# One step of a state-space layer and an attention layer with norms

A Trainium2 kernel in Tile, and a series of changes to it. Each change is traced through the code, then its result is given.

The kernel carries 512 sequence positions and eight samples of four positions through a gated state-space layer, a key/value projection and an attention layer with a gated output projection. Weights and activations of the large projections are split into high and low `F32R` parts, and each of their products is three matmul passes summed in PSUM. In the last phase a driver loop resumes 49 `attend`, `sample` and `combine` generators in stages, and between stages `run` advances a `filler` generator that yields after every matmul of the query, gate and output projections. The query and gate projections work on pairs of weight tiles with seven half-size products per pair. Large tiles share the 13 slots of `slab`, PSUM tiles use the tags `pj` and `ss`, semaphore waits follow from tile accesses and slot releases, and `pin` and `hold` keep chosen instructions in program order.

## The inputs

The reference program's inputs, by name, type and shape:

~~~text
x_prompt: float32 [1, 512, 1024]
x_sample: float32 [8, 4, 1024]
state_ssm: float32 [1, 8, 32, 64, 128]
state_conv: float32 [1, 8, 3, 3072]
cache_kv: float32 [8, 1024, 2, 8, 128]
a_norm: float32 [1, 1024]
a_w_in: float32 [1, 1024, 5152]
a_conv_w: float32 [1, 4, 3072]
a_conv_b: float32 [1, 3072]
a_dt_bias: float32 [1, 32]
a_A_log: float32 [1, 32]
a_D: float32 [1, 32]
a_gate_norm: float32 [1, 2048]
a_w_out: float32 [1, 2048, 1024]
rel_bias: float32 [32, 24]
kv_norm: float32 [1024]
w_kv: float32 [1024, 2048]
b_norm: float32 [1, 1024]
b_w_in: float32 [1, 1024, 4096]
b_w_out: float32 [1, 1024, 1024]
final_norm: float32 [1024]
~~~

## The kernel

This version passes the check below. Parts that the changes do not touch are left out, as marked.

~~~python
import math
from contextlib import ExitStack
import numpy as np
import concourse.bacc as bacc
import concourse.bass as bass
import concourse.tile as tile
from concourse import mybir
from concourse._compat import with_exitstack
from concourse.masks import make_identity
F32 = mybir.dt.float32
F32R = mybir.dt.float32r
AF = mybir.ActivationFunctionType
ALU = mybir.AluOpType
AX = mybir.AxisListType
D = 1024
SEQ = 512
NB = 8
TS = 4
T = SEQ + NB * TS
HA = 256
HB = T - HA
KD = D // 128
NH = 32
HP = 64
NG = 4
NST = 128
INNER = 2048
CONV = 3072
NCT = CONV // 128
ATH = 8
PAST = 1024
NU = 640
SK = NU + TS
V0N = 32 * 63
V1N = 160
VN = V0N + 2 * V1N
EPS = 1e-5
NEG = -1e30
SLAB = 13
Z_AT = {1: range(2, 4), 2: range(4, 6), 3: range(6, 16)}
IN_ORDER = []
# ... lines 42 to 46 left out
OCN, SKIP = 2, 1
POOL_A = (0, 1, 2, 3)
POOL_B = (0, 1, 2)
PRO, OFF, PACE = 9, 8, (57, 62, 64, 44)
LA, FA, FB = 2, 12, 12
TH = T // 2
PE_ = SEQ - TH
def _bucket(dist):
    n = np.maximum(dist, 0)
    nf = np.maximum(n, 1).astype(np.float32)
    large = 16 + (np.log(nf / np.float32(16.0)) / np.float32(math.log(2048 / 16)) * np.float32(16.0)).astype(np.int32)
    return np.where(n < 16, n, np.minimum(large, 31))
def _one_hot(dist, valid):
    oh = np.zeros((33, dist.size), np.float32)
    d = np.where(valid, dist, 0).reshape(-1)
    v = valid.reshape(-1)
    col = np.arange(d.size)
    oh[_bucket(d)[v], col[v]] = 1.0
    oh[32, col[~v]] = 1.0
    return oh
def _union():
    low = np.arange(512)
    return np.concatenate([low[low % 16 < TS], np.arange(512, PAST)])
# ... lines 70 to 114 left out
):
# ... lines 116 to 118 left out
    def pin(ins):
        if pinned[0]:
            tc.keep_in_program_order(ins)
    hold = tc.keep_in_program_order
    def mm(*a, **k):
        pin(nc.tensor.matmul(*a, **k))
    def transpose(*a):
        pin(nc.tensor.transpose(*a))
    const = ctx.enter_context(tc.tile_pool(name="const", bufs=1))
    slab = ctx.enter_context(tc.tile_pool(name="slab", bufs=SLAB))
    wpool = ctx.enter_context(tc.tile_pool(name="wpool", bufs=2))
    psum = ctx.enter_context(tc.tile_pool(name="psum", bufs=1, space=bass.MemoryType.PSUM))
    dram = ctx.enter_context(tc.tile_pool(name="dram", bufs=1, space=bass.MemoryType.DRAM))
    def half(name, dt=F32, shape=(128, 4, T)):
        return slab.tile(list(shape), dt, name=name, tag="s")
    def pj(name, cols=512):
        return psum.tile([128, cols], F32, name=name, tag="pj", bufs=3)
    def pss(name, shape=(128, 512)):
        return psum.tile(list(shape), F32, name=name, tag="ss", bufs=5)
    def f32(ap):
        return ap.bitcast(F32)
# ... lines 140 to 142 left out
    gn = const.tile([128, 56], F32, name="gn")
    dma(gn, gains)
    g_a, g_gate, g_kv, g_b, g_f = gn[:, 0:8], gn[:, 8:24], gn[:, 24:32], gn[:, 32:40], gn[:, 40:48]
    ident = const.tile([128, 128], F32, name="ident")
    make_identity(nc, ident)
    ones = const.tile([128, 128], F32, name="ones")
    nc.vector.memset(ones, 1.0)
    inv = const.tile([128, 2], F32, name="inv")
# ... lines 151 to 153 left out
    epst = const.tile([128, 1], F32, name="epst")
    nc.vector.memset(epst, EPS)
    warm = const.tile([128, 1], F32, name="warm")
    nc.scalar.activation(warm, epst, AF.Sqrt)
    csts = const.tile([128, 166], F32, name="csts")
    nc.gpsimd.dma_start(csts, cst)
    tri, smask, sel, hls = csts[:, 0:128], csts[:, 128:144], csts[:, 144:160], csts[:, 160:166]
    def fetch_w(src):
        raw = wpool.tile([128, 8, 128], F32, name="wraw", bufs=3)
        dma(raw, src)
        return raw
    def split_w(raw, both=None, lo_eng=nc.vector, fixed=False):
        if both is None:
            hi = wpool.tile([128, 8, 128], F32R, name="whi", bufs=2)
            lo = wpool.tile([128, 8, 128], F32R, name="wlo", bufs=2)
        else:
            hi, lo = both[:, 0], both[:, 1]
        a = nc.scalar.activation(hi, raw, AF.Copy)
        b = lo_eng.tensor_tensor(lo, raw, f32(hi), op=ALU.subtract)
        if fixed:
            hold(a)
            hold(b)
        return hi, lo
    def load_w(src, both=None, lo_eng=nc.vector):
        raw = fetch_w(src)
        with tc.high_priority():
            return split_w(raw, both, lo_eng)
    def hi_lo_rows(out, src, c, rows=128):
        nc.scalar.activation(out, src, AF.Copy, scale=hls[0:rows, c + 1:c + 2])
        nc.vector.scalar_tensor_tensor(out, src, hls[0:rows, c:c + 1], f32(out), op0=ALU.mult, op1=ALU.add)
    def thrice(dst, src):
        nc.gpsimd.tensor_copy(dst[:, :, 0:3 * TS].rearrange("p b (r c) -> p b r c", r=3),
                              src.rearrange("p (b c) -> p b c", c=TS)[:, :, None, :].to_broadcast([128, src.shape[1] // TS, 3, TS]))
    def proj_steps(p, ws, act_h, act_l, c0, c1, k0=0, k1=None):
        n = len(ws) * 8
        o = p[:, 0:c1 - c0]
        for k in range(k0, n if k1 is None else k1):
            hi, lo = ws[k // 8]
            ah, al = act_h[k // 4][:, k % 4, c0:c1], act_l[k // 4][:, k % 4, c0:c1]
            mm(o, hi[:, k % 8, :], ah, start=k == 0, stop=False)
            yield
            mm(o, hi[:, k % 8, :], al, start=False, stop=False)
            yield
            mm(o, lo[:, k % 8, :], ah, start=False, stop=k == n - 1)
            yield
    def full(*a, **k):
        for _ in proj_steps(*a, **k):
            pass
    BLK = (0, 128, 256, 384, T - 128)
    def ms_add(ms, sq, inv, first, last):
        for b, c0 in enumerate(BLK):
            mm(ms[:, b:b + 1], sq[:, c0:c0 + 128], inv, start=first and b == 0, stop=last, skip_group_check=True)
    def rstd_of(ms):
        sd = const.tile([128, 5], F32, name="sd", bufs=2)
        nc.scalar.activation(sd, ms[:, 0:5], AF.Sqrt, bias=epst)
        nc.vector.reciprocal(sd, sd)
        dgl = half("dg", shape=(128, 4, 136))
        dg = dgl[:, :, 0:128]
        nc.vector.tensor_tensor(dg, ident[:, None, :].to_broadcast([128, 4, 128]),
# ... lines 213 to 218 left out
        rs = const.tile([128, T], F32, name="rstd", tag="rstd", bufs=2)
# ... lines 220 to 222 left out
    def rstd_fin(ms, n, b0s, dg, scale=1.0, later=False, keep=lambda ins: ins):
        nb = len(b0s)
        sd = const.tile([128, 5], F32, name="sd", bufs=2)
# ... lines 226 to 231 left out
        def spread():
            rp = pss("rp")
            mm(rp[:, 0:n], ones, dg[:, 0:n], start=True, stop=True)
            return rp
        return spread if later else spread()
    h1d = dram.tile([128, KD, T], F32, name="h1d")
    bvd = dram.tile([8, 32, VN], F32, name="bvd")
    bsd = dram.tile([8, 3, TS, SK], F32, name="bsd")
    aed = dram.tile([2, 128, 128], F32, name="aed")
    sed0 = dram.tile([128, 2, 8], F32, name="sed0")
    sed = dram.tile([2, NH, 32], F32, name="sed")
    vnd = dram.tile([NB, TS, ATH, 128], F32, name="vnd")
    kvd = dram.tile([ATH, 128, T + SEQ], F32, name="kvd")
    def dap(t, off, ap):
        a = t[:]
        return bass.AP(tensor=a.tensor, offset=a.offset + off, ap=ap)
    actx = ExitStack()
    wk = actx.enter_context(tc.tile_pool(name="wk_a", bufs=2))
    ac = actx.enter_context(tc.tile_pool(name="ac", bufs=1))
    def tt(name, cols=T):
        return wk.tile([128, cols], F32, name=name, tag="t", bufs=4)
# ... lines 253 to 258 left out
    wd = wk.tile([128, 8, 32], F32, name="wd", bufs=1)
    dma(wd, w_dt)
    dcs = ac.tile([128, 2], F32, name="dcs")
# ... lines 262 to 265 left out
    cvp = ac.tile([128, NCT, 5], F32, name="cvp")
    dma(cvp, convp)
    scv = ac.tile([128, NCT, NB, 3], F32, name="scv")
    dma(scv, sconv)
    dsk = ac.tile([128, 16], F32, name="dsk")
    dma(dsk, dskip)
    cvo = ac.tile([128, NCT, 27], F32, name="cvo")
    sqx = [half("sqx0"), half("sqx1")]
    def by_row(t, c0):
        return t[:, c0:c0 + NB * TS].rearrange("p (b c) -> p b c", c=TS)
    def conv_in(ti, pa):
        cb = tt("cb", 3 + SEQ + NB * 7)
        cs = cb[:, 3 + SEQ:].rearrange("p (b c) -> p b c", c=7)
        nc.gpsimd.memset(cb[:, 0:3], 0.0)
        nc.gpsimd.tensor_copy(cs[:, :, 0:3], scv[:, ti])
        nc.scalar.copy(cb[:, 3:3 + HA], pa[:, 0:HA])
        return cb, cs
    def conv_in2(cbs, pb):
        cb, cs = cbs
        nc.scalar.copy(cb[:, 3 + HA:3 + SEQ], pb[:, 0:SEQ - HA])
        nc.scalar.copy(cs[:, :, 3:7], by_row(pb, SEQ - HA))
    first = [16, 20, 0]
    def part(t, k, c0, c1):
        return t[k // 4][:, k % 4, c0:c1]
    rs_x = const.tile([128, T], F32, name="rstd", tag="rstd", bufs=2)
    msx = [pss("msa"), pss("msb")]
    def x_sum(i, k, n, first_, last):
        c0, c1 = ((0, HA), (HA, T))[i]
        for kk in range(k, k + n):
            mm(msx[i][:, 0:c1 - c0], ones, part(sqx, kk, c0, c1), start=first_ and kk == k, stop=last and kk == k + n - 1)
    def x_rstd(i):
        c0, c1 = ((0, HA), (HA, T))[i]
        hold(nc.scalar.activation(rs_x[:, c0:c1], msx[i][:, 0:c1 - c0], AF.Sqrt, bias=epst, scale=1.0 / D))
    def x_inv(c0, c1):
        hold(nc.vector.reciprocal(rs_x[:, c0:c1], rs_x[:, c0:c1]))
    def x_mul(k, c0, c1):
        xk = part(x_t, k, c0, c1)
        hold(nc.vector.scalar_tensor_tensor(xk, xk, g_a[:, k:k + 1], rs_x[:, c0:c1], op0=ALU.mult, op1=ALU.mult))
    def x_high(k, c0, c1):
        hold(nc.scalar.activation(part(x_h, k, c0, c1), part(x_t, k, c0, c1), AF.Copy))
    def x_low(k, c0, c1):
        hold(nc.vector.tensor_tensor(part(x_l, k, c0, c1), part(x_t, k, c0, c1), f32(part(x_h, k, c0, c1)), op=ALU.subtract))
    def passes(p, w, c0, c1, high=True, low=True, between=None):
        hi, lo = w
        o = p[:, 0:c1 - c0]
        for k in range(KD if high else 0):
            mm(o, hi[:, k, :], part(x_h, k, c0, c1), start=k == 0, stop=False)
            mm(o, hi[:, k, :], part(x_l, k, c0, c1), start=False, stop=False)
            if between:
                between(k)
        for k in range(KD if low else 0):
            mm(o, lo[:, k, :], part(x_h, k, c0, c1), start=False, stop=k == KD - 1)
# ... lines 318 to 330 left out
    hi = wpool.tile([128, 8, 128], F32R, name="whi", bufs=2)
    lo = wpool.tile([128, 8, 128], F32R, name="wlo", bufs=2)
# ... lines 333 to 336 left out
    def square_b(k):
        hold(nc.scalar.activation(part(sqx, k, HA, T), part(x_t, k, HA, T), AF.Square))
# ... lines 339 to 373 left out
    tok = ac.tile([128, 6, 3, NH], F32, name="tok")
    dec = ac.tile([128, 12, NH], F32, name="dec")
    nega = ac.tile([128, 1], F32, name="nega")
    dp = [None]
    def dt_proj():
        dp[0] = pss("dp")
        for k in range(KD):
            for j in range(4):
                xk = x_t[k // 4][:, k % 4, :]
                o = dp[0][32 * j:32 * j + 32]
                mm(o[:, 0:128], wd[:, k, :], xk[:, 128 * j:128 * j + 128], start=k == 0, stop=False, skip_group_check=True)
                mm(o[:, 128:136], wd[:, k, :], xk[:, SEQ + 8 * j:SEQ + 8 * j + 8], start=False, stop=k == KD - 1,
                   skip_group_check=True)
# ... lines 387 to 421 left out
    def spread_decays():
        dx = pss("dx")
        mm(dx[:, 0:384], ones, dgs.rearrange("p a b -> p (a b)"), start=True, stop=True)
        dv = dx[:, 0:384].rearrange("p (r j h) -> p r j h", r=3, j=4)
        nc.scalar.copy(dec[:, 0:4], dv[:, 0])
        nc.scalar.copy(dec[:, 4:12].rearrange("p (j r) h -> p r j h", r=2), dv[:, 1:3])
# ... lines 428 to 442 left out
    def conv(ti, pa, pb, out):
        cbs = conv_in(ti, pa)
        conv_in2(cbs, pb)
        conv_out(ti, cbs, out)
# ... lines 447 to 460 left out
    def samp(a):
        v = a[:, SEQ + 3:SEQ + 4]
        return bass.AP(tensor=v.tensor, offset=v.offset, ap=[v.ap[0], [7, NB], [1, TS]])
    def bc(ap, n):
        return ap[:, :, None].to_broadcast([ap.shape[0], ap.shape[1], n])
    BT, CT = half("BT"), half("CT")
# ... lines 467 to 469 left out
    ssq = ac.tile([128, T], F32, name="ssq")
    def conv_dst(ti):
        if ti >= 16:
            return (BT if ti < 20 else CT)[:, ti % 4, :]
        if ti % 4 == 0:
            xs_t[ti // 4] = half("xs")
        return xs_t[ti // 4][:, ti % 4, :]
    def conv_tile(ti, w):
        pa, pb = pj("pa"), pj("pb")
        yield from proj_steps(pa, [w], x_h, x_l, 0, HA)
        yield from proj_steps(pb, [w], x_h, x_l, HA, T)
        conv(ti, pa[:, 0:HA], pb[:, 0:HB], conv_dst(ti))
    def z_part(g, i, th, p, c0, c1):
        p = p[:, 0:c1 - c0]
        nc.scalar.activation(th[:, c0:c1], p, AF.Tanh, scale=0.5)
        nc.vector.scalar_tensor_tensor(uz_t[g][:, i, c0:c1], th[:, c0:c1], 1.0, p, op0=ALU.add, op1=ALU.mult)
# ... lines 486 to 497 left out
    def gate_skip(g):
        v, xs = v_t[g], xs_t[g]
        for i in range(4):
            vi = v[:, i, :]
            nc.vector.scalar_tensor_tensor(vi, xs[:, i, :], dsk[:, 4 * g + i:4 * g + i + 1], vi, op0=ALU.mult, op1=ALU.add)
        v_done.add(g)
        for i in range(z_done.get(g, 0)):
            gate_mul_a(g, i)
# ... lines 506 to 516 left out
    def ssm_chunk(g, c):
# ... lines 518 to 523 left out
        m_t = wk.tile([128, 8, 128], F32, name="m", bufs=2)
# ... lines 525 to 535 left out
        bt = wk.tile([128, 128], F32, name="btok")
        nc.scalar.copy(bt, cbp[:, 128:256])
        xph = xp.rearrange("p a (h d) -> p (a h) d", d=HP)
        xdt = wk.tile([128, 8, HP], F32, name="xdt", tag="xd", bufs=3)
        nc.vector.tensor_tensor(xdt, xph, bc(tok[:, c, 1, hs], HP), op=ALU.mult)
        xdd = wk.tile([128, 8, HP], F32, name="xdd", tag="xd", bufs=3)
        nc.vector.tensor_tensor(xdd, xph, bc(tok[:, c, 2, hs], HP), op=ALU.mult)
        cbm = wk.tile([128, 128], F32, name="cbm")
# ... lines 544 to 546 left out
        if c:
            ea = wk.tile([128, 4, 128], F32, name="ea", bufs=1)
# ... lines 549 to 554 left out
        sn = wk.tile([128, 8, HP], F32, name="st")
# ... lines 556 to 576 left out
    def ssm_quad(g, q):
        xs, v, G = xs_t[g], v_t[g], grp[g]
        hs = slice(8 * g, 8 * g + 8)
        if q == 0:
            bp = wk.tile([128, 2, 4, 32], F32, name="bp", bufs=1)
            cp = wk.tile([128, 2, 4, 32], F32, name="cp", bufs=1)
# ... lines 583 to 587 left out
            as_ = wk.tile([128, 8, 32], F32, name="as", bufs=1)
            dma(as_, dap(sed, 8 * g * 32, [[0, 128], [32, 8], [1, 32]]))
            es = wk.tile([128, 4, 32], F32, name="es", bufs=1)
# ... lines 591 to 596 left out
        for jp in range(2):
            s_t.append(wk.tile([128, 2, 512], F32, name="s0", bufs=2))
            dma(s_t[jp], s0[g, :, 4 * q + 2 * jp:4 * q + 2 * jp + 2, :])
        xpd = wk.tile([128, 4, 4, 32], F32, name="xpd", bufs=1)
# ... lines 601 to 613 left out
        bt = wk.tile([128, 128], F32R, name="btr", bufs=1)
        hi_lo_rows(bt, cbp[:, 128:256], 0)
        cbm = wk.tile([128, 16], F32, name="cbs")
        with tc.high_priority():
            nc.vector.tensor_tensor(cbm, cbp[:, 0:16], smask, op=ALU.mult)
        yos = wk.tile([128, 512], F32, name="yos", bufs=1)
        nc.scalar.copy(yos, yo)
        xph = xp.rearrange("p a (h d) -> p (a h) d", d=HP)
        xdt = wk.tile([128, 8, HP], F32, name="xdt", tag="xd", bufs=3)
        with tc.high_priority():
            nc.vector.tensor_tensor(xdt, xph, bc(tok[:, 4 + q, 1, hs], HP), op=ALU.mult)
        xdd = wk.tile([128, 8, HP], F32, name="xdd", tag="xd", bufs=3)
        with tc.high_priority():
            nc.vector.tensor_tensor(xdd, xph, bc(tok[:, 4 + q, 2, hs], HP), op=ALU.mult)
        xr = wk.tile([128, 8, HP], F32R, name="xr", bufs=1)
        hi_lo_rows(xr, xdd, 2)
        ms = wk.tile([128, 8, 16], F32, name="ms")
# ... lines 631 to 646 left out
        tmp = wk.tile([128, 4, 4, TS], F32, name="ytmp")
# ... lines 648 to 651 left out
        def update(j):
            up = pss("up", (128, 8, HP))
            mm(up.rearrange("p a b -> p (a b)"), bt[32 * j:32 * j + 32, :],
               xr[32 * j:32 * j + 32].rearrange("p a b -> p (a b)"), start=True, stop=True)
            sv = s_t[j // 2][:, j % 2, :].rearrange("p (a b) -> p a b", b=HP)
            nc.vector.tensor_tensor(sv, up, sv, op=ALU.add)
            if j % 2:
                nc.scalar.dma_start(ssmS[g, :, 4 * q + j - 1:4 * q + j + 1, :], s_t[j // 2])
# ... lines 660 to 663 left out
    def v_split(g, i):
        gg = g_gate[:, 4 * g + i:4 * g + i + 1]
        if i == 0:
            v_h[g], v_l[g] = half("vh", F32R), half("vl", F32R)
        nc.scalar.activation(v_h[g][:, i, :], v_t[g][:, i, :], AF.Copy, scale=gg)
        nc.vector.scalar_tensor_tensor(v_l[g][:, i, :], v_t[g][:, i, :], gg, f32(v_h[g][:, i, :]),
                                       op0=ALU.mult, op1=ALU.subtract)
    v_h, v_l = [None] * 4, [None] * 4
    def filler_a():
        nxt = load_w(w_in[5])
        for i, (kind, t) in enumerate(IN_ORDER):
# ... lines 675 to 682 left out
            if kind == "z" and t in (13, 14):
                for j in range(4):
                    v_split(t - 13, j)
    def run(n):
        for _ in range(n):
            if next(fill, 0) == 0:
                return
# ... lines 690 to 734 left out
    wk = bctx.enter_context(tc.tile_pool(name="wk_b", bufs=2))
    h1 = [wk.tile([128, 4, T], F32, name=f"h1_{i}", bufs=1) for i in range(2)]
    def perm(ap, n):
        return ap.rearrange("p (n i r) -> p n r i", n=n, r=4)
    def blk(ap, n):
        return ap.rearrange("p (n r i) -> p n r i", n=n, r=4)
    h_h = [half("hh0", F32R), half("hh1", F32R)]
    h_l = [half("hl0", F32R), half("hl1", F32R)]
    hss = wk.tile([128, T], F32, name="hss", bufs=1)
    def h1_tile(m, pa, pb):
        xk = wk.tile([128, T], F32, name="xk", bufs=2)
# ... lines 746 to 758 left out
        sq = wk.tile([128, T], F32, name="sqb", bufs=2)
        nc.scalar.activation(sq, hm, AF.Square)
        (nc.gpsimd if m < KD - 1 else nc.vector).tensor_tensor(hss, hss, sq, op=ALU.add)
    def load_out(m):
        return [load_w(w_out[m, :, 0:8, :]), load_w(w_out[m, :, 8:16, :])]
    def bias_tables():
        rl = wk.tile([66, 384], F32, name="rl", tag="tv", bufs=2)
        relt = wk.tile([66, 384], F32R, name="relt", bufs=1)
# ... lines 767 to 769 left out
        relt = relt.rearrange("p (a b) -> p a b", a=3)
        def hot(t_, src):
            for i in range(2):
                nc.gpsimd.dma_start(t_[33 * i:33 * i + 33], src)
        def fetch(q):
            oh = wk.tile([66, 2 * SK], F32R, name="oh", tag="tb", bufs=2)
            if q < 2:
                oh = oh[:, 0:VN // 2]
                hot(oh, ohp[:, q * (VN // 2):(q + 1) * (VN // 2)])
            elif q < 8:
                oh = oh.rearrange("p (a b) -> p a b", a=2)
                hot(oh, ohs[:, 2 * q - 4:2 * q - 2, :])
            return oh
        nxt = fetch(0)
        yield
        for q in range(8):
            oh, nxt = nxt, fetch(q + 1)
            if q < 2:
                ov = wk.tile([128, VN // 2], F32, name="ov", tag="tv", bufs=2)
# ... lines 789 to 801 left out
            bsr = wk.tile([128, 2, SK], F32, name="bsr", tag="tv", bufs=2)
# ... lines 803 to 840 left out
    vsn = wk.tile([32, ATH, 128], F32, name="vsn", bufs=1)
    def v_out(h, pa, pb):
        vt = wk.tile([128, T], F32, name="vt", tag="vt", bufs=4)
# ... lines 844 to 852 left out
        vb = wk.tile([128, 4, 128], F32, name="vb", tag="xk", bufs=2)
# ... lines 854 to 856 left out
    def k_out(h, pa, pb):
        kt = wk.tile([128, T], F32, name="kt", tag="vt", bufs=4)
        nc.vector.tensor_tensor(kt[:, 0:HA], pa[:, 0:HA], rs_h[:, 0:HA], op=ALU.mult)
        nc.vector.tensor_tensor(kt[:, HA:T], pb[:, 0:HB], rs_h[:, HA:T], op=ALU.mult)
        dma(kvT[:, h, :], kt)
        dma(kvd[h, :, 0:T], kt)
        yield
# ... lines 864 to 866 left out
    for i, (f, h, wi) in enumerate(order):
# ... lines 868 to 885 left out
        else:
            full(pa, w, h_h, h_l, 0, HA, 0, 5)
            next(prev, 0)
            full(pa, w, h_h, h_l, 0, HA, 5)
        if i + 1 < len(order):
            nxt = load_w(wkv[order[i + 1][2]])
        full(pb, w, h_h, h_l, HA, T, 0, 4)
        next(prev, 0)
        next(tables, 0)
        full(pb, w, h_h, h_l, HA, T, 4)
        if i == 1:
            next(prev, 0)
        prev = f(h, pa, pb)
        next(prev)
        next(tables, 0)
        if i == 8:
            dma(vnd[:].rearrange("b t h d -> (b t) h d"), vsn)
    quarters = [half(f"bq{j}", F32R) for j in range(7)]
    def bq(j, k):
        return quarters[j][:, k, 0:TH], quarters[j][:, k, TH:T]
    for k in range(4):
        b1, b2 = (wk.tile([128, T], F32, name="hb", tag="vt", bufs=4) for _ in range(2))
        for t_, kk in ((b1, k), (b2, k + 4)):
            nc.vector.scalar_tensor_tensor(t_, h1[kk // 4][:, kk % 4, :], g_b[:, kk:kk + 1], rs_h, op0=ALU.mult, op1=ALU.mult)
        ts_ = wk.tile([128, 4, TH], F32, name="bt", tag="tb", bufs=2)
        b11, b12, b21, b22 = b1[:, 0:TH], b1[:, TH:T], b2[:, 0:TH], b2[:, TH:T]
        s1, s2, s3, s4 = (ts_[:, j, :] for j in range(4))
        nc.vector.tensor_tensor(s1, b12, b11, op=ALU.subtract)
        nc.vector.tensor_tensor(s2, b22, s1, op=ALU.subtract)
        nc.vector.tensor_tensor(s3, b22, b12, op=ALU.subtract)
        nc.vector.tensor_tensor(s4, s2, b21, op=ALU.subtract)
        for j, src in enumerate((b11, s2, b21, s3, s1, s4, b22)):
            hh, hl = bq(j, k)
            nc.scalar.activation(hh, src, AF.Copy)
            nc.vector.tensor_tensor(hl, src, f32(hh), op=ALU.subtract)
    for i in range(2):
        dma(h1d[:, 4 * i:4 * i + 4, :], h1[i])
    bctx.close()
    bctx = ExitStack()
    wk = bctx.enter_context(tc.tile_pool(name="wk_d", bufs=2))
    y_t = [half("y0"), half("y1")]
    y_h, y_l = [None, None], [None, None]
    o_s = half("os", shape=(128, 2, ATH, 128))
    sums_ = half("sums").rearrange("p a b -> p (a b)")
    lse = wk.tile([128, 16], F32, name="lse", bufs=1)
    lsm = wk.tile([128, 16], F32, name="lsm", bufs=1)
    u_s = wk.tile([128, ATH, NB * TS], F32, name="us", bufs=1)
    y_s = wk.tile([128, ATH, NB * TS], F32, name="ys", bufs=1)
    qpad = [wk.tile([128, NB, 32], F32, name=f"qpad{i}", bufs=1) for i in range(3)]
    sbt = wk.tile([128, SK], F32, name="sbt", bufs=1)
    for t_ in qpad + [sbt]:
        nc.gpsimd.memset(t_, 0.0)
    scale = 1.0 / math.sqrt(128.0)
    qp_t, kv_t = {}, {}
    def fetch_kv(h):
        kv_t[h] = kv = half("kv")
        dma(kv[:, 0, :], kvd[h, :, 0:T])
        dma(kv[:, 1, 0:SEQ], kvd[h, :, T:T + SEQ])
        for n in range(4):
            dma(kv[32 * n:32 * n + 32, 2, 0:SEQ].rearrange("p (r d) -> p r d", r=4),
                dap(kvd, h * 128 * (T + SEQ) + T + 128 * n, [[T + SEQ, 32], [32 * (T + SEQ), 4], [1, 128]]))
    def samples(ap):
        return ap.rearrange("p (b t) -> p b t", t=TS)
    s2_, s3_, s4_ = (sums_[:, 512 * j:512 * j + 512].rearrange("p (a b) -> p a b", b=128) for j in range(3))
    u2, u3 = sums_[:, 1536:1536 + TH], sums_[:, 1536 + TH:1536 + 2 * TH]
    w_hi = [wpool.tile([128, 8, 128], F32R, name="whi", bufs=2) for _ in range(2)]
    w_lo = [wpool.tile([128, 8, 128], F32R, name="wlo", bufs=2) for _ in range(2)]
    def q_evac(t, half_, p, other=None, sign=1.0):
        h, g = t
        if t not in qp_t:
            qp_t[t] = wk.tile([128, SEQ], F32, name="qp", bufs=7)
        n = PE_ if half_ else TH
        qs = qpad[h % 3][:, :, TS * g:TS * g + TS]
        for o, c0, c1 in ((qp_t[t][:, TH * half_:TH * half_ + n], 0, n), (qs, n, TH))[0:1 + half_]:
            src = p[:, c0:c1]
            if c0:
                src = samples(src)
            if other is None:
                nc.scalar.activation(o, src, AF.Copy, scale=scale)
                continue
            add = other[:, c0:c1]
            nc.vector.scalar_tensor_tensor(o, src, sign * scale, samples(add) if c0 else add, op0=ALU.mult, op1=ALU.add)
    def gate_evac(t, half_, p, other=None, sign=1.0):
        h = t[0]
        if other is None:
            c = p
        else:
            c = wk.tile([128, 512], F32, name="s", bufs=3)[:, 0:TH]
            nc.vector.scalar_tensor_tensor(c, p, sign, other, op0=ALU.mult, op1=ALU.add)
        th = wk.tile([128, 512], F32, name="s", bufs=3)[:, 0:TH]
        nc.scalar.activation(th, c, AF.Tanh, scale=0.5)
        n = PE_ if half_ else TH
        yt = y_t[h // 4][:, h % 4, TH * half_:TH * half_ + n]
        u = yt if h == 7 else th[:, 0:n]
        nc.vector.scalar_tensor_tensor(u, th[:, 0:n], 1.0, c[:, 0:n], op0=ALU.add, op1=ALU.mult)
        if half_:
            nc.vector.scalar_tensor_tensor(u_s[:, h, :], th[:, n:TH], 1.0, c[:, n:TH], op0=ALU.add, op1=ALU.mult)
        if h == 7:
            gated.add((7, half_))
            return
        assert h in att_done
        nc.vector.scalar_tensor_tensor(yt, yt, 0.5, u, op0=ALU.mult, op1=ALU.mult)
        y_split(h, TH * half_, TH * half_ + n)
    gated, att_done = set(), set()
    def pair_filler():
        raws, src = {}, {}
        def fetch(p):
            if p < len(pairs):
                raws[p] = [fetch_w(wb[i]) for i in pairs[p][1]]
        def sums(p):
            if p >= len(pairs):
                return
            ro, rp = raws.pop(p)
            with tc.high_priority():
                nc.vector.tensor_tensor(s3_, ro[:, 0:4], rp[:, 0:4], op=ALU.subtract)
                nc.vector.tensor_tensor(rp[:, 0:4], rp[:, 0:4], rp[:, 4:8], op=ALU.add)
                nc.vector.tensor_tensor(s2_, rp[:, 0:4], ro[:, 0:4], op=ALU.subtract)
                nc.vector.tensor_tensor(s4_, ro[:, 4:8], s2_, op=ALU.subtract)
            src[p] = (ro[:, 0:4], s2_, ro[:, 4:8], s3_, rp[:, 0:4], rp[:, 4:8], s4_)
        def place(b):
            i = b % 4
            return (t_[i // 2][:, 4 * (i % 2):4 * (i % 2) + 4] for t_ in (w_hi, w_lo))
        def cast(b):
            p, j = divmod(b, 7)
            if p >= len(pairs):
                return
            hi, lo = place(b)
            with tc.high_priority():
                nc.scalar.activation(hi, src[p][j], AF.Copy)
                nc.vector.tensor_tensor(lo, src[p][j], f32(hi), op=ALU.subtract)
        def product(b, j, o, fresh, last):
            hi, lo = place(b)
            for k in range(4):
                ah, al = bq(j, k)
                mm(o, hi[:, k, :], ah, start=fresh and k == 0, stop=False, skip_group_check=True)
                yield
                mm(o, hi[:, k, :], al, start=False, stop=False, skip_group_check=True)
                yield
                mm(o, lo[:, k, :], ah, start=False, stop=k == 3, skip_group_check=True)
                yield
        fetch(0)
        sums(0)
        for b in range(3):
            cast(b)
        for p, (evac, _, ta, tb) in enumerate(pairs):
            sc = scale if evac is q_evac else 1.0
            last = p == len(pairs) - 1
            ps = {}
            for j in range(7):
                if j == 0:
                    fetch(p + 1)
                if j == 4:
                    sums(p + 1)
                cast(7 * p + j + 3)
                key = (0, 1, 0, 2, 3, 4, 3)[j]
                if key not in ps:
                    ps[key] = pj("pab"[0:2] if key % 2 == 0 else "pb")[:, 0:TH]
                o = ps[key]
                yield from product(7 * p + j, j, o, j not in (2, 6), True)
                with tc.high_priority():
                    if j == 0:
                        nc.scalar.activation(u2, o, AF.Copy, scale=sc)
                    elif j == 1:
                        nc.vector.scalar_tensor_tensor(u2, o, sc, u2, op0=ALU.mult, op1=ALU.add)
                    elif j == 2:
                        evac(ta, 0, o)
                    elif j == 3:
                        nc.vector.scalar_tensor_tensor(u3, o, sc, u2, op0=ALU.mult, op1=ALU.add)
                    elif j == 4:
                        evac(tb, 1, o, u3)
                    elif j == 5:
                        evac(tb, 0, o, u3, -1.0)
                    else:
                        evac(ta, 1, o, u2)
                if last and j in (0, 2):
                    y_alloc(j // 2)
        sample_y()
    def split2(dh, dl, src):
        nc.scalar.activation(dh, src, AF.Copy)
        nc.vector.tensor_tensor(dl, src, f32(dh), op=ALU.subtract)
    late_split = []
    def y_split(h, c0, c1):
        i, k = h // 4, h % 4
        if y_h[i] is None:
            late_split.append((h, c0, c1))
            return
        split2(y_h[i][:, k, c0:c1], y_l[i][:, k, c0:c1], y_t[i][:, k, c0:c1])
    def y_alloc(i):
        y_h[i], y_l[i] = half("yh", F32R), half("yl", F32R)
        for a in [a for a in late_split if a[0] // 4 == i]:
            late_split.remove(a)
            y_split(*a)
    def bias_tile(h):
        bt = wk.tile([128, 512], F32, name="bt", bufs=2)
        for r in range(4):
            dma(bt[32 * r:32 * r + 32, 0:256].rearrange("p (a c) -> p a c", c=32),
                dap(bvd, h * 32 * VN + r * 8 * 63 + 31, [[VN - 1, 32], [63, 8], [1, 32]]))
            dma(bt[32 * r:32 * r + 32, 256:512].rearrange("p (a c) -> p a c", a=2),
                dap(bvd, h * 32 * VN + V0N + 31, [[VN - 1, 32], [V1N, 2], [1, 128]]))
        return bt
    def attend(h, n):
# ... lines 1087 to 1103 left out
        s_ = wk.tile([128, 512], F32, name="s", bufs=3)
        mx = wk.tile([128, 4], F32, name="mx", bufs=4)
        s12 = s_[:, g0:g0 + 2 * w].rearrange("p (a c) -> p a c", a=2)
        nc.vector.tensor_tensor_reduce(out=s12, in0=sp[:, g0:g0 + 2 * w].rearrange("p (a c) -> p a c", a=2),
                                       in1=bt12[:, :, 128 - w:128], scale=1.0, scalar=-3e38,
                                       op0=ALU.add, op1=ALU.max, accum_out=mx[:, 1:2])
        nc.vector.tensor_tensor_reduce(out=s_[:, 0:g0], in0=sp[:, 0:g0], in1=bt[:, 256 - g0:256], scale=1.0,
                                       scalar=-3e38, op0=ALU.add, op1=ALU.max, accum_out=mx[:, 0:1])
        nc.vector.tensor_scalar(mx[:, 2:3], mx[:, 0:1], mx[:, 1:2], -1.0, op0=ALU.max, op1=ALU.mult)
        nc.scalar.activation(s_[:, 0:g0 + 2 * w], s_[:, 0:g0 + 2 * w], AF.Exp, bias=mx[:, 2:3], accum_out=mx[:, 3:4])
        nc.vector.tensor_tensor(s12[:, 0, :], s12[:, 0, :], s12[:, 1, :], op=ALU.add)
        nc.vector.reciprocal(mx[:, 3:4], mx[:, 3:4])
        yield
        tp = pss("ptp", (128, 3, 128))
        nk = g0 // 128
        for i in range(nk):
            transpose(tp[:, i, :], s_[:, 128 * i:128 * i + 128], ident)
        transpose(tp[0:w, 2, :], s_[:, g0:g0 + w], ident)
        pt = wk.tile([128, 3, 128], F32, name="pt", bufs=2)
        nc.scalar.copy(pt[:, 0:nk, :], tp[:, 0:nk, :])
        nc.vector.tensor_copy(pt[0:w, 2, :], tp[0:w, 2, :])
        yield
        pv = pss("pv")[:, 0:128]
        for i in range(nk):
            b = n - nk + 1 + i
            mm(pv, pt[:, i, :], vb[:, b, :], start=i == 0, stop=False, skip_group_check=True)
        for r in range(4):
            mm(pv[32 * r:32 * r + 32, :], pt[0:w, 2, 32 * r:32 * r + 32], vr[0:w, r, :],
               start=False, stop=True, skip_group_check=True)
        on = wk.tile([128, 128], F32, name="on", bufs=1)
        nc.scalar.activation(on, pv, AF.Copy, scale=mx[:, 3:4])
        yield
        transpose(op[:, 128 * n:128 * n + 128], on, ident)
        op_n[h] = op_n.get(h, 0) + 1
        yt = y_t[h // 4][:, h % 4, :]
        if h == 7 and op_n[h] % 2 == 0:
            c0 = HA if n > 1 else 0
            assert len(gated) == 2
            nc.vector.scalar_tensor_tensor(yt[:, c0:c0 + HA], op[:, c0:c0 + HA], 0.5, yt[:, c0:c0 + HA], op0=ALU.mult, op1=ALU.mult)
            y_split(h, c0, c0 + HA)
# ... lines 1144 to 1146 left out
    def sample_bias(h):
        for j in range(4):
            dma(sbt[32 * j:32 * j + 12, :], dap(bsd, h * 12 * SK, [[SK, 12], [1, SK]]))
    def sample(h, q):
# ... lines 1151 to 1154 left out
        vn = wk.tile([TS, 4, 128], F32, name="vn", bufs=1)
# ... lines 1156 to 1158 left out
        for jp in range(2):
            kc.append(wk.tile([128, 2, NU], F32, name="kc", bufs=2))
# ... lines 1161 to 1166 left out
        ss = wk.tile([128, SK], F32, name="ss", bufs=1)
        mx = wk.tile([128, 4], F32, name="mxs", bufs=2)
        i16 = 2 * h + q
        nc.vector.tensor_tensor_reduce(out=ss[:, 0:512], in0=s1, in1=sbt[:, 0:512], scale=1.0, scalar=-3e38,
                                       op0=ALU.add, op1=ALU.max, accum_out=mx[:, 0:1])
        nc.vector.tensor_tensor_reduce(out=ss[:, 512:SK], in0=s2[:, 0:SK - 512], in1=sbt[:, 512:SK], scale=1.0,
                                       scalar=-3e38, op0=ALU.add, op1=ALU.max, accum_out=mx[:, 1:2])
        nc.vector.tensor_scalar(mx[:, 2:3], mx[:, 0:1], mx[:, 1:2], -1.0, op0=ALU.max, op1=ALU.mult)
        nc.scalar.activation(ss, ss, AF.Exp, bias=mx[:, 2:3], accum_out=lsm[:, i16:i16 + 1])
        nc.gpsimd.tensor_copy(lse[:, i16:i16 + 1], mx[:, 2:3])
        nc.vector.reciprocal(mx[:, 3:4], lsm[:, i16:i16 + 1])
        vc = []
        for jp in range(2):
            vc.append(wk.tile([128, 2, 5, 128], F32, name="vc", bufs=2))
            dma(vc[jp], cv[h, q, :, 2 * jp:2 * jp + 2, :, :])
        yield
        w1, w2 = pss("w1", (128, 4, 128)), pss("w2", (128, 2, 128))
        for i in range(5):
            transpose((w1[:, i, :] if i < 4 else w2[:, 0, :]), ss[:, 128 * i:128 * i + 128], ident)
        transpose(w2[0:TS, 1, :], ss[:, NU:SK], ident)
        wt = wk.tile([128, 6, 128], F32, name="wt", bufs=1)
        nc.scalar.copy(wt[:, 0:4, :], w1)
        nc.vector.tensor_copy(wt[:, 4, :], w2[:, 0, :])
        nc.vector.tensor_copy(wt[0:TS, 5, :], w2[0:TS, 1, :])
        yield
        so = pss("so")[:, 0:128]
        for i in range(6):
            for j in range(4):
                rows = slice(32 * j, 32 * j + 32)
                if i < 5:
                    mm(so[rows, :], wt[:, i, rows], vc[j // 2][:, j % 2, i, :], start=i == 0, stop=False, skip_group_check=True)
                else:
                    mm(so[rows, :], wt[0:TS, 5, rows], vn[:, j, :], start=False, stop=True, skip_group_check=True)
        nc.scalar.activation(o_s[:, q, h, :], so, AF.Copy, scale=mx[:, 3:4])
    def combine():
        nc.scalar.activation(lsm, lsm, AF.Ln)
        nc.vector.tensor_tensor(lse, lsm, lse, op=ALU.subtract)
        lp = pss("lp")
        transpose(lp[0:16, 0:128], lse, ident)
# ... lines 1206 to 1212 left out
        def all_groups(a):
            return a[:, None, :, :].to_broadcast([16, 3, 4, TS])
# ... lines 1215 to 1239 left out
    def sample_y():
        if len(late_smp) == 1:
            nc.vector.scalar_tensor_tensor(y_s, y_s, 0.5, u_s, op0=ALU.mult, op1=ALU.mult)
            for i in range(2):
                split2(y_h[i][:, :, SEQ:T], y_l[i][:, :, SEQ:T], y_s[:, 4 * i:4 * i + 4, :])
        late_smp.append(1)
    op_t, op_n, bt_t, late_smp = {}, {}, {}, []
    qs_ = [(h, g) for h in range(ATH) for g in range(3)]
    pairs = [(q_evac, (3 * qs_[i][0] + qs_[i][1], 3 * qs_[i + 1][0] + qs_[i + 1][1]), qs_[i], qs_[i + 1])
             for i in range(0, 24, 2)]
    for at, ga, gb in ((8, 0, 1), (13, 2, 3), (14, 7, 5), (15, 4, 6)):
        pairs.insert(at, (gate_evac, (24 + ga, 24 + gb), (ga,), (gb,)))
    def filler():
        yield from pair_filler()
        yield from out_proj()
    def out_proj():
        h2 = [half("h2"), half("h2")]
        for i in range(2):
            dma(h2[i], h1d[:, 4 * i:4 * i + 4, :])
        e = half("e").rearrange("p a b -> p (a b)")
        accs, tmps = [e[:, HB * i:HB * i + HB] for i in range(2)], [e[:, HB * (2 + i):HB * (3 + i)] for i in range(2)]
        dgs = [e[:, HB * (4 + i):HB * (5 + i)] for i in range(2)]
        wos = {}
        def get(m):
            if m < KD and m not in wos:
                wos[m] = load_w(wo[m], half("wo", F32R, (128, 2, 8, 128)) if m < KD - 2 else None, nc.gpsimd)
        def norm_sum(part, c0, c1):
            n = c1 - c0
            b0s = (0, 128, n - 128) if n > 256 else (0, 128)
            ms = pss("ms")
            for s_ in (0, 1):
                for b, b0 in enumerate(b0s):
                    mm(ms[:, b:b + 1], (accs, tmps)[s_][part if s_ == 0 else 1][:, b0:b0 + 128], inv_d,
                       start=s_ == 0 and b == 0, stop=s_ == 1, skip_group_check=True)
            return ms, n, b0s
        def norm_mul(sums, part, c0, c1):
            ms, n, b0s = sums
            rs = rstd_fin(ms, n, b0s, dgs[part])
            for m in range(0, KD, 2):
                hm = h2[m // 4][:, m % 4:m % 4 + 2, c0:c1]
                nc.vector.tensor_tensor(hm, hm, rs[:, None, 0:n].to_broadcast([128, 2, n]), op=ALU.mult)
                dma(yT[:, m:m + 2, c0:c1], hm)
        get(0)
        parts = ((HA, T), (0, HA))
        for part, (c0, c1) in enumerate(parts):
            n = c1 - c0
            acc = accs[part]
            for m in range(KD):
                get(m + 1)
                p = pj("pa")
                yield from proj_steps(p, [wos[m]], y_h, y_l, c0, c1)
                if part and m == 0:
                    sums = norm_sum(0, *parts[0])
                if part and m == 1:
                    norm_mul(sums, 0, *parts[0])
                hm = h2[m // 4][:, m % 4, c0:c1]
                sq = acc if m == 0 else tmps[m % 2]
                nc.vector.tensor_tensor(hm, p[:, 0:n], hm, op=ALU.add)
                nc.scalar.activation(sq[:, 0:n], hm, AF.Square)
                if 0 < m < KD - 1:
                    nc.gpsimd.tensor_tensor(acc[:, 0:n], acc[:, 0:n], sq[:, 0:n], op=ALU.add)
                nc.scalar.activation(hm, hm, AF.Copy, scale=g_f[:, m:m + 1])
        norm_mul(norm_sum(1, *parts[1]), 1, *parts[1])
    ahead = [0]
    def run(n):
        m = min(n, ahead[0]) if n > OCN else 0
        ahead[0] -= m
        for _ in range(n - m):
            if next(fill, 0) == 0:
                return
    units = [(f, (h, i)) for h in range(ATH - 1) for f, i in
             ((attend, 0), (sample, 0), (attend, 1), (attend, 2), (sample, 1), (attend, 3))]
    units += [(attend, (7, 2)), (sample, (7, 0)), (sample, (7, 1)), (attend, (7, 3)), (combine, ()), (attend, (7, 0)), (attend, (7, 1))]
    fill = filler()
    fetch_kv(0)
    for _ in range(2 * 84):
        next(fill)
    fetch_kv(1)
    live = []
    for u in range(len(units) + LA + 1):
        i = u - LA
        if u == len(units) - 3 + SKIP:
            ahead[0] = ATH * OCN
        if i >= 1:
            next(live[i - 1], 0)
        if 0 <= i < len(units):
            next(live[i], 0)
            run(FA)
            next(live[i], 0)
        if u < len(units):
            f, a = units[u]
            if f is attend and a[0] not in bt_t:
                bt_t[a[0]] = bias_tile(a[0])
            if f is attend and a[1] == 2 and 0 < a[0] < ATH - 1:
                fetch_kv(a[0] + 1)
            live.append(f(*a))
            next(live[u])
        run(FB)
    run(10000)
    bctx.close()
_IN = ("xT", "w_in", "w_dt", "w_out", "wkv", "wb", "wo", "gains", "convp", "dconst", "dskip", "sconv", "s0", "ck", "cv",
       "rel", "ohp", "ohs", "cst", "seg")
_OUT = {
    "yT": (128, KD, T),
    "kvT": (128, 16, T),
    "convT": (128, NCT, 27),
# ... lines 1346 to 1348 left out
def _pack(i):
    i = {k: np.asarray(v) for k, v in i.items()}
    def wtiles(w, k):
        n = w.shape[1] // 128
        return w.reshape(k, 128, n, 128).transpose(2, 1, 0, 3)
    def cols(v):
        return v.reshape(-1, 128).T
# ... lines 1356 to 1367 left out
    out = {
# ... lines 1369 to 1378 left out
        "dconst": np.tile(np.stack([i["a_dt_bias"][0], i["a_A_log"][0]], 1), (4, 1)),
# ... lines 1380 to 1412 left out
def kernel(**inputs):
    from concourse.bass_utils import run_bass_kernel_spmd
    arrays = _pack(inputs)
    nc = bacc.Bacc("TRN2", target_bir_lowering=False, num_devices=1)
    ins = [nc.dram_tensor(k, arrays[k].shape, mybir.dt.from_np(arrays[k].dtype), kind="ExternalInput").ap() for k in _IN]
    outs = [nc.dram_tensor(k, s, F32, kind="ExternalOutput").ap() for k, s in _OUT.items()]
    with tile.TileContext(nc) as tc:
        tile_yoco_step(tc, *ins, *outs)
    r = run_bass_kernel_spmd(nc, [arrays], core_ids=[0])
    return _unpack(r.results[0])
~~~

## The check

Each version is built for the chip and then run in the instruction-level simulator with its race detector on. The run must end, and the outputs must be finite and agree with the reference within bounds. A version can fail by a data race (a PSUM bank conflict among them), a semaphore race, a deadlock, NaN or inf, wrong values, a read of memory that it has not written, or a refusal by the build. The simulator fills memory that was never written with NaN and refuses most reads of bytes that still belong to an earlier tile. Tile gives a tile its slot at its first write; tiles of one tag take their slots in the order in which the code first writes them, while other ready work may be reordered; a deadlock over slots is found when the kernel is built.

## Change 1, to the kernel above

~~~diff
--- before.py
+++ after.py
@@ -1262,7 +1262,7 @@
         wos = {}
         def get(m):
             if m < KD and m not in wos:
-                wos[m] = load_w(wo[m], half("wo", F32R, (128, 2, 8, 128)) if m < KD - 2 else None, nc.gpsimd)
+                wos[m] = load_w(wo[m], half("wo", F32R, (128, 2, 8, 128)), nc.gpsimd)
         def norm_sum(part, c0, c1):
             n = c1 - c0
             b0s = (0, 128, n - 128) if n > 256 else (0, 128)
~~~

The change makes `get` place the split halves of all eight `wo` weight tiles in slab tiles, where the last two previously went to the `whi` and `wlo` tiles of `wpool`. Two things are to be checked: whether the `SLAB` slots can hold eight `wo` tiles beside `h2`, `e`, `y_h` and `y_l` through both passes of `out_proj`, and whether `split_w` fills every part of `both` that `proj_steps` reads.

`SLAB = 13` is the `bufs` of tag `"s"`, which `half` gives every tile. In `out_proj` both passes over `parts` use the two `h2` tiles, `e` and the four tiles of `y_h` and `y_l`, which leaves 13 − 7 = 6 slots. The test `m not in wos` keeps each weight from the first pass, and the second pass reads `wos[m]` again for every `m`. Weights 0 to 5 therefore fill the six slots, and the seventh waits at its first write, `nc.scalar.activation(hi, raw, AF.Copy)`.

A weight's slot is freed only after its matmuls in the second pass. Those write a `p = pj("pa")` of the second pass, and `pj` tiles are first written in code order, so the `p` of `m` = 6 in the first pass comes first. Its first matmul reads `wos[6]`, the tile that is waiting. The circle is closed.

`hi, lo = both[:, 0], both[:, 1]` are two `[128, 8, 128]` views, each written whole, so `split_w` fills what `proj_steps` reads. The count remains fifteen tiles for thirteen slots, a deadlock.

Verdict: it deadlocks.

Result: the version deadlocked.

~~~text
DeadlockException: Deadlock detected!
Tile wo_11674 (needed by I-11677, InstActivation from kernel.py::171) is waiting for a slot of tag 's' of pool 'slab' (bufs=13); all of that tag's slots are held by e_11486, h2_11482, h2_11483, wo_11487, wo_11492, wo_11538, wo_11572, wo_11606, wo_11640, yh_11271, yh_11336, yl_11272, yl_11337.
If the tiles on a line above must be live at the same time, raise bufs= for their tag or give some of them another tag.
  line 1419, in kernel: with tile.TileContext(nc) as tc:
~~~

## Change 2, to the kernel above

~~~diff
--- before.py
+++ after.py
@@ -184,17 +184,19 @@
     def thrice(dst, src):
         nc.gpsimd.tensor_copy(dst[:, :, 0:3 * TS].rearrange("p b (r c) -> p b r c", r=3),
                               src.rearrange("p (b c) -> p b c", c=TS)[:, :, None, :].to_broadcast([128, src.shape[1] // TS, 3, TS]))
-    def proj_steps(p, ws, act_h, act_l, c0, c1, k0=0, k1=None):
+    def proj_steps(p, ws, act_h, act_l, c0, c1, k0=0, k1=None, order=None):
         n = len(ws) * 8
         o = p[:, 0:c1 - c0]
-        for k in range(k0, n if k1 is None else k1):
+        order = order or range(n)
+        for i in range(k0, n if k1 is None else k1):
+            k = order[i]
             hi, lo = ws[k // 8]
             ah, al = act_h[k // 4][:, k % 4, c0:c1], act_l[k // 4][:, k % 4, c0:c1]
-            mm(o, hi[:, k % 8, :], ah, start=k == 0, stop=False)
+            mm(o, hi[:, k % 8, :], ah, start=i == 0, stop=False)
             yield
             mm(o, hi[:, k % 8, :], al, start=False, stop=False)
             yield
-            mm(o, lo[:, k % 8, :], ah, start=False, stop=k == n - 1)
+            mm(o, lo[:, k % 8, :], ah, start=False, stop=i == n - 1)
             yield
     def full(*a, **k):
         for _ in proj_steps(*a, **k):
@@ -989,19 +991,26 @@
     gated, att_done = set(), set()
     def pair_filler():
         raws, src = {}, {}
-        def fetch(p):
+        def fetch(p, i):
             if p < len(pairs):
-                raws[p] = [fetch_w(wb[i]) for i in pairs[p][1]]
-        def sums(p):
+                raws.setdefault(p, []).append(fetch_w(wb[pairs[p][1][i]]))
+        def sums(p, step):
             if p >= len(pairs):
                 return
-            ro, rp = raws.pop(p)
             with tc.high_priority():
-                nc.vector.tensor_tensor(s3_, ro[:, 0:4], rp[:, 0:4], op=ALU.subtract)
-                nc.vector.tensor_tensor(rp[:, 0:4], rp[:, 0:4], rp[:, 4:8], op=ALU.add)
-                nc.vector.tensor_tensor(s2_, rp[:, 0:4], ro[:, 0:4], op=ALU.subtract)
-                nc.vector.tensor_tensor(s4_, ro[:, 4:8], s2_, op=ALU.subtract)
-            src[p] = (ro[:, 0:4], s2_, ro[:, 4:8], s3_, rp[:, 0:4], rp[:, 4:8], s4_)
+                ro = raws[p][0]
+                if step == 0:
+                    src[p] = [ro[:, 0:4], s2_, ro[:, 4:8], s3_, None, None, s4_]
+                    rp = raws[p][1]
+                    src[p][4:6] = rp[:, 0:4], rp[:, 4:8]
+                    nc.vector.tensor_tensor(s3_, ro[:, 0:4], rp[:, 0:4], op=ALU.subtract)
+                elif step == 1:
+                    rp = raws[p][1]
+                    nc.vector.tensor_tensor(rp[:, 0:4], rp[:, 0:4], rp[:, 4:8], op=ALU.add)
+                    nc.vector.tensor_tensor(s2_, rp[:, 0:4], ro[:, 0:4], op=ALU.subtract)
+                else:
+                    nc.vector.tensor_tensor(s4_, ro[:, 4:8], s2_, op=ALU.subtract)
+                    del raws[p]
         def place(b):
             i = b % 4
             return (t_[i // 2][:, 4 * (i % 2):4 * (i % 2) + 4] for t_ in (w_hi, w_lo))
@@ -1023,8 +1032,10 @@
                 yield
                 mm(o, lo[:, k, :], ah, start=False, stop=k == 3, skip_group_check=True)
                 yield
-        fetch(0)
-        sums(0)
+        fetch(0, 0)
+        fetch(0, 1)
+        for step in range(3):
+            sums(0, step)
         for b in range(3):
             cast(b)
         for p, (evac, _, ta, tb) in enumerate(pairs):
@@ -1032,10 +1043,10 @@
             last = p == len(pairs) - 1
             ps = {}
             for j in range(7):
-                if j == 0:
-                    fetch(p + 1)
-                if j == 4:
-                    sums(p + 1)
+                if j in (0, 2):
+                    fetch(p + 1, j // 2)
+                if j >= 4:
+                    sums(p + 1, j - 4)
                 cast(7 * p + j + 3)
                 key = (0, 1, 0, 2, 3, 4, 3)[j]
                 if key not in ps:
@@ -1121,7 +1132,7 @@
         transpose(tp[0:w, 2, :], s_[:, g0:g0 + w], ident)
         pt = wk.tile([128, 3, 128], F32, name="pt", bufs=2)
         nc.scalar.copy(pt[:, 0:nk, :], tp[:, 0:nk, :])
-        nc.vector.tensor_copy(pt[0:w, 2, :], tp[0:w, 2, :])
+        nc.scalar.copy(pt[0:w, 2, :], tp[0:w, 2, :])
         yield
         pv = pss("pv")[:, 0:128]
         for i in range(nk):
@@ -1186,8 +1197,8 @@
         transpose(w2[0:TS, 1, :], ss[:, NU:SK], ident)
         wt = wk.tile([128, 6, 128], F32, name="wt", bufs=1)
         nc.scalar.copy(wt[:, 0:4, :], w1)
-        nc.vector.tensor_copy(wt[:, 4, :], w2[:, 0, :])
-        nc.vector.tensor_copy(wt[0:TS, 5, :], w2[0:TS, 1, :])
+        nc.scalar.copy(wt[:, 4, :], w2[:, 0, :])
+        nc.scalar.copy(wt[0:TS, 5, :], w2[0:TS, 1, :])
         yield
         so = pss("so")[:, 0:128]
         for i in range(6):
@@ -1262,7 +1273,7 @@
         wos = {}
         def get(m):
             if m < KD and m not in wos:
-                wos[m] = load_w(wo[m], half("wo", F32R, (128, 2, 8, 128)) if m < KD - 2 else None, nc.gpsimd)
+                wos[m] = load_w(wo[m], half("wo", F32R, (128, 2, 8, 128)) if m < KD - 2 else None)
         def norm_sum(part, c0, c1):
             n = c1 - c0
             b0s = (0, 128, n - 128) if n > 256 else (0, 128)
@@ -1287,7 +1298,7 @@
             for m in range(KD):
                 get(m + 1)
                 p = pj("pa")
-                yield from proj_steps(p, [wos[m]], y_h, y_l, c0, c1)
+                yield from proj_steps(p, [wos[m]], y_h, y_l, c0, c1, order=(0, 1, 2, 3, 5, 7, 6, 4))
                 if part and m == 0:
                     sums = norm_sum(0, *parts[0])
                 if part and m == 1:
@@ -1309,7 +1320,7 @@
                 return
     units = [(f, (h, i)) for h in range(ATH - 1) for f, i in
              ((attend, 0), (sample, 0), (attend, 1), (attend, 2), (sample, 1), (attend, 3))]
-    units += [(attend, (7, 2)), (sample, (7, 0)), (sample, (7, 1)), (attend, (7, 3)), (combine, ()), (attend, (7, 0)), (attend, (7, 1))]
+    units += [(sample, (7, 0)), (attend, (7, 2)), (sample, (7, 1)), (attend, (7, 3)), (combine, ()), (attend, (7, 0)), (attend, (7, 1))]
     fill = filler()
     fetch_kv(0)
     for _ in range(2 * 84):
@@ -1324,8 +1335,6 @@
             next(live[i - 1], 0)
         if 0 <= i < len(units):
             next(live[i], 0)
-            run(FA)
-            next(live[i], 0)
         if u < len(units):
             f, a = units[u]
             if f is attend and a[0] not in bt_t:
@@ -1334,6 +1343,9 @@
                 fetch_kv(a[0] + 1)
             live.append(f(*a))
             next(live[u])
+        if 0 <= i < len(units):
+            run(FA)
+            next(live[i], 0)
         run(FB)
     run(10000)
     bctx.close()
~~~

The change spreads `fetch` and `sums` over several steps, adds an `order` to `proj_steps`, moves some copies and subtractions between engines, and reorders `units` and the driver loop. Two things are to be checked: whether every source in `src` is final before `cast` reads it and unchanged until its last read, and whether the new issue order meets the `att_done` and `gated` assertions and lets every slot be freed.

A step runs `fetch` (at `j` = 0 and 2), then `sums(p + 1, j - 4)` (from `j` = 4), then `cast(7 * p + j + 3)`, which at `j` = 4, 5, 6 casts sources 0, 1, 2 of the next pair. `s3_` is made at 4, before step 1 adds into `rp`; its old value was cast at 0. `s2_` is made at 5, just before its cast. `s4_` is made at 6; its old value was cast at 3. Old `rp` (read until 2), new `ro` and new `rp` fit three `wraw` slots. Every source is final and stands.

A pair takes 84 calls of `fill`, and 192 + 24(u − 2) calls precede iteration u. `attend(6, 3)` takes its fourth `next` at u = 44, after 1,200 calls; head 6 is gated from call 1,321, and earlier heads have more room. `gated` is full at call 1,261; `attend(7, 3)` closes at u = 48, after at least 1,280.

The matmuls that read gated values start with `out_proj`, call 1,345. Even with the 16 calls `ahead` holds back made up, u = 50 opens after 1,344 and first issues the last `attend`'s transposes. Every `s_` is released without them, so a waiting `th` gets its slot.

Verdict: it passes the check.

Result: the version passed the check.

## Change 3, to the kernel above

~~~diff
--- before.py
+++ after.py
@@ -924,7 +924,8 @@
     bctx = ExitStack()
     wk = bctx.enter_context(tc.tile_pool(name="wk_d", bufs=2))
     y_t = [half("y0"), half("y1")]
-    y_h, y_l = [None, None], [None, None]
+    y_l = [t_.bitcast(F32R) for t_ in y_t]
+    y_h = [None, None]
     o_s = half("os", shape=(128, 2, ATH, 128))
     sums_ = half("sums").rearrange("p a b -> p (a b)")
     lse = wk.tile([128, 16], F32, name="lse", bufs=1)
@@ -1057,8 +1058,10 @@
                         evac(tb, 0, o, u3, -1.0)
                     else:
                         evac(ta, 1, o, u2)
-                if last and j in (0, 2):
-                    y_alloc(j // 2)
+                if p == len(pairs) - 2 and j == 0:
+                    y_alloc(0)
+                if last and j == 0:
+                    y_alloc(1)
         sample_y()
     def split2(dh, dl, src):
         nc.scalar.activation(dh, src, AF.Copy)
~~~

The change initialises `y_l` with `F32R` views of `y_t` and calls `y_alloc(0)` in the last pair but one and `y_alloc(1)` after the last pair's first product. Two things are to be checked: whether the tiles that `y_alloc` creates can get slab slots while `quarters` still has products to feed, and whether `y_l[i]` names the same, fully written storage in `y_split`, `sample_y` and `out_proj`.

At pair 14 the 13 slots of `slab` hold two `y_t`, `o_s`, `sums_`, seven `quarters` and the `kv` tiles of heads 6 and 7. Head 7's was fetched at unit 39, after 1,092 calls of `fill`, so it stands ahead of `y_alloc(0)`, which runs at call 1,189. `y_alloc(0)` needs two slots: head 6's `kv` goes after `attend(6, 3)`, unit 41, and `quarters[0]` after pair 15's first product. `y_alloc(1)` then takes those of `quarters[1]` and `quarters[2]`, last read by the next two products. The products read `bq` and cast weights and write `pj` tiles; none reads `y_h` or `y_l`. They go on while the splits wait, so all four tiles get slots.

While `y_h[i] is None`, `y_split` only appends to `late_split`. `y_alloc` replaces both `y_h[i]` and `y_l[i]` with new tiles before it replays that list, so no split writes the initial view. All later users index the same lists. `gate_evac` covers columns 0:272 and 272:512, head 7 covers 0:256 and 256:512, and `sample_y` covers 512:544. The storage is one and fully written.

Verdict: it passes the check.

Result: the version passed the check.

## Change 4, on top of change 2

~~~diff
--- before.py
+++ after.py
@@ -909,9 +909,9 @@
         b1, b2 = (wk.tile([128, T], F32, name="hb", tag="vt", bufs=4) for _ in range(2))
         for t_, kk in ((b1, k), (b2, k + 4)):
             nc.vector.scalar_tensor_tensor(t_, h1[kk // 4][:, kk % 4, :], g_b[:, kk:kk + 1], rs_h, op0=ALU.mult, op1=ALU.mult)
-        ts_ = wk.tile([128, 4, TH], F32, name="bt", tag="tb", bufs=2)
+        ta, tb = (wk.tile([128, 2, TH], F32, name="bt", tag="sqb", bufs=2) for _ in range(2))
         b11, b12, b21, b22 = b1[:, 0:TH], b1[:, TH:T], b2[:, 0:TH], b2[:, TH:T]
-        s1, s2, s3, s4 = (ts_[:, j, :] for j in range(4))
+        s1, s2, s3, s4 = ta[:, 0, :], ta[:, 1, :], tb[:, 0, :], tb[:, 1, :]
         nc.vector.tensor_tensor(s1, b12, b11, op=ALU.subtract)
         nc.vector.tensor_tensor(s2, b22, s1, op=ALU.subtract)
         nc.vector.tensor_tensor(s3, b22, b12, op=ALU.subtract)
@@ -969,12 +969,13 @@
             nc.vector.scalar_tensor_tensor(o, src, sign * scale, samples(add) if c0 else add, op0=ALU.mult, op1=ALU.add)
     def gate_evac(t, half_, p, other=None, sign=1.0):
         h = t[0]
+        spare = kv_t[max(kv_t)][:, 3, :]
         if other is None:
             c = p
         else:
-            c = wk.tile([128, 512], F32, name="s", bufs=3)[:, 0:TH]
+            c = spare[:, 0:TH]
             nc.vector.scalar_tensor_tensor(c, p, sign, other, op0=ALU.mult, op1=ALU.add)
-        th = wk.tile([128, 512], F32, name="s", bufs=3)[:, 0:TH]
+        th = spare[:, TH:T]
         nc.scalar.activation(th, c, AF.Tanh, scale=0.5)
         n = PE_ if half_ else TH
         yt = y_t[h // 4][:, h % 4, TH * half_:TH * half_ + n]
@@ -1132,7 +1133,7 @@
         transpose(tp[0:w, 2, :], s_[:, g0:g0 + w], ident)
         pt = wk.tile([128, 3, 128], F32, name="pt", bufs=2)
         nc.scalar.copy(pt[:, 0:nk, :], tp[:, 0:nk, :])
-        nc.scalar.copy(pt[0:w, 2, :], tp[0:w, 2, :])
+        nc.vector.tensor_copy(pt[0:w, 2, :], tp[0:w, 2, :])
         yield
         pv = pss("pv")[:, 0:128]
         for i in range(nk):
@@ -1197,8 +1198,8 @@
         transpose(w2[0:TS, 1, :], ss[:, NU:SK], ident)
         wt = wk.tile([128, 6, 128], F32, name="wt", bufs=1)
         nc.scalar.copy(wt[:, 0:4, :], w1)
-        nc.scalar.copy(wt[:, 4, :], w2[:, 0, :])
-        nc.scalar.copy(wt[0:TS, 5, :], w2[0:TS, 1, :])
+        nc.vector.tensor_copy(wt[:, 4, :], w2[:, 0, :])
+        nc.vector.tensor_copy(wt[0:TS, 5, :], w2[0:TS, 1, :])
         yield
         so = pss("so")[:, 0:128]
         for i in range(6):
~~~

The change puts the differences `s1` to `s4` in two `sqb` tiles, keeps the temporaries of `gate_evac` in row 3 of the newest `kv` tile, and returns three copies to the vector engine. Two things are to be checked: whether that row is otherwise unused and its slot still held whenever `gate_evac` runs, and whether the two `sqb` buffers hold all four differences until their last reads.

`fetch_kv` fills rows 0, 1 and 2 of a `(128, 4, T)` tile, so row 3 is free; `c` takes its columns 0:272 and `th` 272:544. The first gate pair evacuates in calls 709 to 757 of `fill`, u = 23 to 25, when the newest tile is head 4's, fetched at u = 21 for units 24 to 29. The other gate pairs start at call 1,129, u = 41, after head 7's tile was fetched at u = 39. Their last `gate_evac` is call 1,345, at u = 50, the iteration in which `attend(7, 1)` forms `pv`. A release depends on all accessors of the tile, those in row 3 included, so the slot is held. The `y_h` and `y_l` tiles take slots of head 6's `kv` and of `quarters`, not this one.

Each `[128, 2, TH]` tile has 544 columns: `ta` holds `s1` and `s2`, `tb` holds `s3` and `s4`. That is two `sqb` buffers for four differences. Their reads, the `s2` and `s4` subtractions and the two instructions that fill each `bq(j, k)`, precede the next `k` in code and wait for nothing it writes. Both buffers are released in turn.

Verdict: it passes the check.

Result: the version passed the check.

## Change 5, on top of change 2

~~~diff
--- before.py
+++ after.py
@@ -48,7 +48,7 @@
 POOL_A = (0, 1, 2, 3)
 POOL_B = (0, 1, 2)
 PRO, OFF, PACE = 9, 8, (57, 62, 64, 44)
-LA, FA, FB = 2, 12, 12
+LA, FA, FB = 2, 13, 12
 TH = T // 2
 PE_ = SEQ - TH
 def _bucket(dist):
@@ -909,9 +909,9 @@
         b1, b2 = (wk.tile([128, T], F32, name="hb", tag="vt", bufs=4) for _ in range(2))
         for t_, kk in ((b1, k), (b2, k + 4)):
             nc.vector.scalar_tensor_tensor(t_, h1[kk // 4][:, kk % 4, :], g_b[:, kk:kk + 1], rs_h, op0=ALU.mult, op1=ALU.mult)
-        ts_ = wk.tile([128, 4, TH], F32, name="bt", tag="tb", bufs=2)
+        ta, tb = (wk.tile([128, 2, TH], F32, name="bt", tag="sqb", bufs=2) for _ in range(2))
         b11, b12, b21, b22 = b1[:, 0:TH], b1[:, TH:T], b2[:, 0:TH], b2[:, TH:T]
-        s1, s2, s3, s4 = (ts_[:, j, :] for j in range(4))
+        s1, s2, s3, s4 = ta[:, 0, :], ta[:, 1, :], tb[:, 0, :], tb[:, 1, :]
         nc.vector.tensor_tensor(s1, b12, b11, op=ALU.subtract)
         nc.vector.tensor_tensor(s2, b22, s1, op=ALU.subtract)
         nc.vector.tensor_tensor(s3, b22, b12, op=ALU.subtract)
~~~

The change raises `FA` from 12 to 13, so the filler advances further per unit, and places `s1` to `s4` in two `sqb` tiles instead of one `tb` tile. Two things are to be checked: whether every `gate_evac` and head-7 `attend` still finds `att_done` and `gated` as its assertion requires, and whether two `sqb` buffers hold the four differences until their last reads.

With 13, 192 + 25(u − 2) calls of `fill` precede iteration u. `attend(6, 3)` takes its fourth `next` at u = 44, after 1,242 calls, and head 6 is gated from call 1,321. `gated` is full at 1,261; `attend(7, 3)` closes at u = 48, after 1,326, since `ahead` withholds 16 at u = 47. The assertions hold. `ta` and `tb` hold two differences each, read before the next `k` needs the buffers.

Tag `s` of `wk_d` has three buffers. In iteration 48 `attend(7, 0)` and `attend(7, 1)` each hold an `s_`; their releasing transposes come at u = 49 and 50. Call 1,333 runs `evac(tb, 0, o, u3, -1.0)`: `c` takes the third buffer and `th` needs a fourth.

The same iteration passes call 1,345, where `out_proj` begins. `pin` keeps `mm` and `transpose` in program order, so its first matmuls stand ahead of those transposes. Its matmuls from call 1,356 on, still in iteration 48, come after `combine`'s `sample_y` in code and read columns `SEQ:T` of `y_h`, which that `sample_y` fills after one product over all of `u_s`; head 4's part comes from the `gate_evac` of call 1,345, whose temporaries queue behind the waiting `th`. Transposes, matmuls and `th` wait in a circle: a deadlock.

Verdict: it deadlocks.

Result: the version deadlocked.

~~~text
DeadlockException: Deadlock detected!
Tile s_11414 (needed by I-11415, InstActivation from kernel.py::978) is waiting for a slot of tag 's' (without tag= or offset=, a tile's tag is its name) of pool 'wk_d' (bufs=3); all of that tag's slots are held by s_11344, s_11398, s_11412.
Tile wraw_11645 (needed by I-11646, InstDMACopy from kernel.py::163) is waiting for a slot of tag 'wraw' (without tag= or offset=, a tile's tag is its name) of pool 'wpool' (bufs=3); all of that tag's slots are held by wraw_11514, wraw_11564, wraw_11607.
If the tiles on a line above must be live at the same time, raise bufs= for their tag or give some of them another tag.
  line 1431, in kernel: with tile.TileContext(nc) as tc:
~~~
